# A change to a kernel

A Trainium2 kernel in Tile. Each change is traced through the code before it is run; then its result is given, and at the end why.

## The inputs

From the reference program:

~~~python
D_MODEL = 1024
BATCH = 1
SEQ = 1024
DEPTH = 1
CHUNK = 64
D_MIX = D_MODEL
N_GROUPS = 4
GW = D_MIX // N_GROUPS
HEAD_DIM = 64
N_HEADS_GROUP = GW // HEAD_DIM
ATTN_LEFT_CHUNKS = 8
N_BAND = ATTN_LEFT_CHUNKS + 1
REL_CLIP = 256
ATTN_SCALE = HEAD_DIM ** -0.5
NEG_INF = -1e30
RWKV_W_RANK = 32
RWKV_A_RANK = 32
RWKV_G_RANK = 64
RWKV_GN_EPS = HEAD_DIM * 1e-5
LRU_CONV = 4
LRU_C = 8.0
LRU_BLOCKS = N_HEADS_GROUP
LRU_BLOCK_DIM = GW // LRU_BLOCKS
ATTN_COLS = 3 * GW
HGRN_COLS = 4 * GW
RWKV_COLS = 3 * GW + RWKV_W_RANK + RWKV_A_RANK + RWKV_G_RANK
LRU_COLS = 2 * GW
D_IN = ATTN_COLS + HGRN_COLS + RWKV_COLS + LRU_COLS
MLP_HIDDEN = 4 * D_MODEL
RMS_EPS = 1e-6
kernel_name = 'hybrid_chunk_causal_block'
~~~

The reference program's inputs, by name, type and shape:

~~~text
x: float32 [1, 1024, 1024]
norm_mix_pre: float32 [1, 1024]
norm_mix_post: float32 [1, 1024]
norm_mlp_pre: float32 [1, 1024]
norm_mlp_post: float32 [1, 1024]
w_in: float32 [1, 1024, 3200]
w_out: float32 [1, 1024, 1024]
attn_rel_bias: float32 [1, 4, 513]
hgrn_lb_logits: float32 [1, 256]
hgrn_norm: float32 [1, 256]
rwkv_mu: float32 [1, 896]
rwkv_w0: float32 [1, 256]
rwkv_w2: float32 [1, 32, 256]
rwkv_a0: float32 [1, 256]
rwkv_a2: float32 [1, 32, 256]
rwkv_g2: float32 [1, 64, 256]
rwkv_k_k: float32 [1, 256]
rwkv_k_a: float32 [1, 256]
rwkv_r_k: float32 [1, 4, 64]
rwkv_ln_w: float32 [1, 256]
rwkv_ln_b: float32 [1, 256]
lru_conv_w: float32 [1, 4, 256]
lru_conv_b: float32 [1, 256]
lru_wa: float32 [1, 4, 64, 64]
lru_ba: float32 [1, 256]
lru_wx: float32 [1, 4, 64, 64]
lru_bx: float32 [1, 256]
lru_lambda: float32 [1, 256]
mlp_w1: float32 [1, 1024, 4096]
mlp_w2: float32 [1, 4096, 1024]
~~~

## The kernel

This version passes the check below. Parts that the changes do not touch are left out, as marked.

~~~python
import math
from contextlib import ExitStack
import concourse.bass as bass
import concourse.tile as tile
from concourse import mybir
from concourse._compat import with_exitstack
F32 = mybir.dt.float32
F32R = mybir.dt.float32r
BF16 = mybir.dt.bfloat16
I32 = mybir.dt.int32
AF = mybir.ActivationFunctionType
ALU = mybir.AluOpType
AX = mybir.AxisListType
MULT, ADD, SUB, MAX, MIN = ALU.mult, ALU.add, ALU.subtract, ALU.max, ALU.min
PSUM = bass.MemoryType.PSUM
DRAM = bass.MemoryType.DRAM
P = 128
D = 1024
SEQ = 1024
TH = 512
NK = 8
NHID = 32
NA, NB, NC, ND = 18, 11, 5, 5
PB = {"fm": 2, "pa": 2, "py": 1, "pb": 2, "ph": 1}
CH = 64
RMS_EPS = 1e-6
GN_EPS = 64 * 1e-5
GELU_C = math.sqrt(2.0 / math.pi)
DECAY_C = math.exp(-0.5)
PRIO_UP = 400
NFILL = 3
NWR, NHL, NHO, NS1, NHL2, NY = 4, 6, 4, 4, 3, 4
GROUPS = (1, 3, 4, 4, 4)
ORDER = ("RALH", "RHAL")
PRIO = {"p1": 700, "R0": 0, "A0": 0, "L0": 0, "H0": 0, "R1": 200, "A1": 0, "L1": 200, "H1": 0}
LEVELS = (32, 16, 8, 4, 2, 1)
VEC = {}
_n = 0
for _name, _w in (("g_pre", 8), ("g_mlp", 8), ("mu", 7), ("w0", 2), ("a0", 2), ("k_k", 2), ("k_a", 2),
                  ("cw", 8), ("cb", 2), ("ba", 2), ("bx", 2), ("lam", 2)):
    VEC[_name] = _n
    _n += _w
NVEC = _n
W_LO, W_K, W_R, W_V = 2560, 2048, 1792, 2304
H_Q, H_F, H_I, H_G = 768, 1024, 1280, 1536
A_Q, A_K, A_V = 0, 256, 512
L_X, L_G = 2688, 2944
def win_groups():
    fm = [W_LO, W_K, W_K + P, W_R, W_R + P, W_V, W_V + P, H_F, H_F + P, H_Q, H_Q + P]
    out = [(c, P) for c in fm]
    out += [(H_I, 256), (H_G, 256)]
    out += [(c, P) for c in (A_K, A_K + P, A_Q, A_Q + P)]
    out += [(A_V, 256)]
    out += [(c, P) for c in (L_X, L_X + P, L_G, L_G + P)]
    return out
@with_exitstack
def body(ctx: ExitStack, tc: tile.TileContext, A: dict, out: bass.AP, dbg=None, stop_after=None):
    nc = tc.nc
    V, S, G, T = nc.vector, nc.scalar, nc.gpsimd, nc.tensor
    const = ctx.enter_context(tc.tile_pool(name="const", bufs=1))
    dram = ctx.enter_context(tc.tile_pool(name="dram", bufs=1, space=DRAM))
    small = ctx.enter_context(tc.tile_pool(name="small", bufs=2))
    uid = [0]
    def nm(base):
        uid[0] += 1
        return f"{base}_{uid[0]}"
    def bank(name, tag="pa"):
        return psp.tile([P, 512], F32, tag=tag, name=nm(name), bufs=PB[tag])
    def load(name, shape, pool=const):
        t = pool.tile(shape, F32, tag=name, name=name)
        nc.sync.dma_start(t[:], A[name])
        return t
    vecs = const.tile([P, NVEC], F32, tag="vecs", name="vecs")
    ident = const.tile([P, P], F32, tag="ident", name="ident")
    ones = const.tile([P, P], F32, tag="ones", name="ones")
    G.memset(ones[:], 1.0)
    bcol = const.tile([P, 4], F32, tag="bcol", name="bcol")
# ... lines 78 to 81 left out
    warm = const.tile([P, 1], F32, tag="warm", name="warm")
    S.activation(warm[:], bcol[:, 0:1], AF.Sqrt)
    B_EPS, B_LN, B_4EPS, B_GN = (bcol[:, i:i + 1] for i in range(4))
    def vec(name, i=0):
        c = VEC[name] + i
        return vecs[:, c:c + 1]
    consts = {}
    def load_consts():
# ... lines 90 to 95 left out
        lm8 = keep.tile([P, 6 * CH], mybir.dt.uint8, tag="lm8", name="lm8")
        V.tensor_copy(lm8[:], lm)
        consts["lmask"] = lm8
        om = keep.tile([P, 25], F32, tag="om", name="om")
        V.tensor_scalar(om[:, 0:7], vecs[:, VEC["mu"]:VEC["mu"] + 7], -1.0, 1.0, MULT, ADD)
        V.tensor_scalar(om[:, 9:11], vecs[:, VEC["k_k"]:VEC["k_k"] + 2], -1.0, None, MULT)
        for i, name in ((13, "bx"), (15, "k_k"), (17, "k_a"), (21, "w0"), (23, "a0")):
            V.tensor_scalar(om[:, i:i + 2], vecs[:, VEC[name]:VEC[name] + 2], 0.5, None, MULT)
        V.tensor_scalar(om[:, 19:21], om[:, 17:19], -1.0, 1.0, MULT, ADD)
        consts["om"] = om
    def wload(src, eng=None):
        wp = wpool[0]
        raw = wp.tile([P, 1024], F32, tag="wr", name=nm("wr"), bufs=2)
        nc.sync.dma_start(raw[:], src)
        hi = wp.tile([P, 1024], F32R, tag="wh", name=nm("wh"))
        S.copy(hi[:], raw[:])
        lo = wp.tile([P, 1024], F32R, tag="wl", name=nm("wl"))
        (eng or G).tensor_tensor(lo[:], raw[:], hi[:].bitcast(F32), SUB)
        return hi, lo
    def split(eng_lo, hi, lo, src, scale=None):
        S.copy(hi, src)
        eng_lo.tensor_tensor(lo, src, hi.bitcast(F32), SUB)
    part1 = ctx.enter_context(ExitStack())
    wpool = [part1.enter_context(tc.tile_pool(name="wp", bufs=2))]
    psp_ = ctx.enter_context(ExitStack())
    psp = psp_.enter_context(tc.tile_pool(name="psp", bufs=1, space=PSUM))
    hp = part1.enter_context(tc.tile_pool(name="hp", bufs=8))
    ma = part1.enter_context(tc.tile_pool(name="ma", bufs=2))
    right = ctx.enter_context(ExitStack())
    keep = right.enter_context(tc.tile_pool(name="keep", bufs=1, side="right"))
    mx = right.enter_context(tc.tile_pool(name="mx", bufs=2, side="right"))
    def u(name, dt=F32):
        return ma.tile([P, 512], dt, tag="ua", name=nm(name), bufs=NA)
    def u3(name, w, dt=F32):
        return ma.tile([P, 512 // w, w], dt, tag="ua", name=nm(name), bufs=NA)
    def ub(name, dt=F32):
        return mx.tile([P, 512], dt, tag="ub", name=nm(name), bufs=NB)
    def uc(name, dt=F32):
        return mx.tile([P, 512], dt, tag="uc", name=nm(name), bufs=NC)
    def ud(name, dt=F32):
        return mx.tile([P, 512], dt, tag="ud", name=nm(name), bufs=ND)
    def ud3(name, w, dt=F32):
        return mx.tile([P, 512 // w, w], dt, tag="ud", name=nm(name), bufs=ND)
    def ub3(name, w, dt=F32):
        return mx.tile([P, 512 // w, w], dt, tag="ub", name=nm(name), bufs=NB)
    def w4(name, shape):
        return mx.tile(shape, F32, tag="w4", name=nm(name), bufs=2)
    early = {}
    lastc = keep.tile([P, 7], F32, name="lastc")
    cum_dummy = None
    x3c = [keep.tile([P, 3], F32, name=f"x3c{j}") for j in range(2)]
    hlast = [keep.tile([P, 1], F32, name=f"hlast{j}") for j in range(2)]
    kk = [keep.tile([P, SEQ], F32, name=f"kk{j}") for j in range(2)]
    vv = keep.tile([P, NK, 256], F32, name="vv")
    sp8 = keep.tile([P, 4], F32, name="sp8")
    zqs = [keep.tile([P, 4, 2, CH], F32, name=f"zq{i}") for i in range(2)]
    rs1 = keep.tile([P, 4], F32, name="rs1")
    hS = [keep.tile([P, CH], F32, name=f"hS{j}") for j in range(2)]
# ... lines 154 to 158 left out
    x1d = dram.tile([SEQ, D], F32, name="x1d")
    mixd = [dram.tile([NK, P, TH], F32, name=f"mixd{i}") for i in range(2)]
    def norm_split(hf, xs, rb):
        hs = []
        for k in range(NK):
            h = xs(k)
            V.scalar_tensor_tensor(h[:], h[:], vec("g_pre", k), rb[:], MULT, MULT)
            hi = hp.tile([P, TH], F32R, tag="hh", name=nm("hh"))
            lo = hp.tile([P, TH], F32R, tag="hl", name=nm("hl"), bufs=10)
            split(V, hi[:], lo[:], h[:])
            hs.append((hi, lo))
        return hs
    def xload(hf, k):
        h = hp.tile([P, TH], F32, tag="hl", name=nm("xT"), bufs=10)
        nc.sync.dma_start(h[:], A["xT"][:, k, hf * TH:(hf + 1) * TH])
        return h
    def inv_rms(pss, rs):
        S.activation(rs[:], pss, AF.Sqrt, bias=B_EPS, scale=1.0 / D)
        V.reciprocal(rs[:], rs[:])
    def spread(rs):
        rb = bank("rb", "fm")
        for t in range(4):
            dg = small.tile([P, P], F32, tag="pdg", name=nm("pdg"))
            V.tensor_scalar(dg[:], ident[:], rs[:, t:t + 1], None, MULT)
            T.matmul(rb[:, t * P:(t + 1) * P], ones[:], dg[:], start=True, stop=True)
        return rb
    def prep0():
        xs, sqs = [], []
# ... lines 187 to 200 left out
        rs = small.tile([P, 4], F32, tag="prs", name=nm("prs"))
# ... lines 202 to 205 left out
    def stats1():
        ss = small.tile([P, 4], F32, tag="prs", name=nm("prs"))
        for t in range(4):
            xt = wpool[0].tile([P, 1024], F32, tag="wr", name=nm("xsq"), bufs=2)
            nc.sync.dma_start(xt[:], A["x"][TH + t * P:TH + (t + 1) * P, :])
            S.activation(xt[:], xt[:], AF.Square, accum_out=ss[:, t:t + 1])
        inv_rms(ss[:], rs1)
    def prep1():
        xs = {k: xload(1, k) for k in range(2)}
        def get(k):
            h = xs[k]
            if k > 0 and k + 1 < NK:
                xs[k + 1] = xload(1, k + 1)
            return h
        return norm_split(1, get, spread(rs1))
    def proj_fm(hs, col):
        wh, wl = early.pop(col) if col in early else wload(wsrc[col][0])
        ps = bank("fm", "fm")
        for k in range(NK):
            hi, lo = hs[k]
            ks = slice(k * P, (k + 1) * P)
            T.matmul(ps[:], wh[:, ks], hi[:], start=(k == 0), stop=False)
            T.matmul(ps[:], wh[:, ks], lo[:], start=False, stop=False)
            T.matmul(ps[:], wl[:, ks], hi[:], start=False, stop=(k == NK - 1))
        return ps
# ... lines 231 to 246 left out
    def mask(i):
        return consts["masks"][:, i * P:(i + 1) * P]
    def c3(ap, t=CH):
        return ap.rearrange("p (c t) -> p c t", t=t)
    rw_state = {}
    def rwkv_shift(hf, ps, j, name):
        om = consts["om"]
        tmp = u("shtmp")
        S.activation(tmp[:], ps[:], AF.Identity, scale=om[:, j:j + 1])
        xs = u(name)
        V.scalar_tensor_tensor(xs[:, 1:TH], ps[:, 0:TH - 1], vec("mu", j), tmp[:, 1:TH], MULT, ADD)
        if hf == 0:
            V.tensor_copy(xs[:, 0:1], tmp[:, 0:1])
            V.tensor_copy(lastc[:, j:j + 1], ps[:, TH - 1:TH])
        else:
            V.scalar_tensor_tensor(xs[:, 0:1], lastc[:, j:j + 1], vec("mu", j), tmp[:, 0:1], MULT, ADD)
        return xs
    def rwkv(hf, hs):
# ... lines 265 to 272 left out
        al, be, kt, rt, vt = [], [], [], [], []
        pbon = bank("pbon")
        lam = small.tile([P, 2, 8], F32, tag="lam", name=nm("lam"))
        for j in range(2):
# ... lines 277 to 287 left out
            E = u("E")
# ... lines 289 to 307 left out
            n2 = small.tile([P, 8], F32, tag="n2", name=nm("n2"))
# ... lines 309 to 341 left out
        bon = small.tile([P, 16], F32, tag="bon", name=nm("bon"))
        S.copy(bon[:], pbon[:, 0:16])
        def prod(lh, rh, uu, p, name):
            ps = bank(name)
            for i in range(2):
                for j in range(2):
                    q = i * 2 + j
                    tsl = slice((2 * uu + i) * P, (2 * uu + i + 1) * P)
                    T.matmul(ps[:, q * P:(q + 1) * P], lh[j][64 * p:64 * p + 64, tsl],
                             rh[j][64 * p:64 * p + 64, tsl], start=True, stop=True)
            return ps[:].rearrange("p (n t) -> p n t", t=P)
# ... lines 353 to 363 left out
        d1 = dram.tile([64, 32, 32], F32, tag="d1", name=nm("d1"), bufs=2)
        d2 = dram.tile([2, 64, 32, 32], F32, tag="d2", name=nm("d2"), bufs=2)
# ... lines 366 to 371 left out
        X = u3("X", 16)
# ... lines 373 to 389 left out
        XT = w4("XT", [P, 16, CH])
# ... lines 391 to 410 left out
        p2 = bank("p2")
# ... lines 412 to 420 left out
        st = small.tile([P, 16, 6], F32, tag="st", name=nm("st"), bufs=1)
        mv = small.tile([P, 16, 2], F32, tag="mv", name=nm("mv"), bufs=1)
        for uu in range(2):
            for i in range(2):
# ... lines 425 to 445 left out
                Rs = mx.tile([P, 256], F32, tag="Rs", name=nm("Rs"), bufs=2)
                Us = mx.tile([P, 256], F32, tag="Us", name=nm("Us"), bufs=2)
# ... lines 448 to 451 left out
                for cc in range(2):
# ... lines 453 to 462 left out
                    if Sbd is not None:
# ... lines 464 to 468 left out
                        SL = mx.tile([P, 2, P], F32, tag="SL", name=nm("SL"), bufs=1)
# ... lines 470 to 486 left out
                    Sn = mx.tile([P, 2, P], F32, tag="Sbd", name=nm("Sbd"), bufs=2)
# ... lines 488 to 506 left out
        rstd = small.tile([P, 16], F32, tag="grs", name=nm("grs"), bufs=1)
# ... lines 508 to 533 left out
    def to_mix(y, hf, f0, tile2k, ptag):
        for j in range(2):
            pm = bank("pm", ptag)
            for t in range(4):
                T.transpose(pm[:, t * P:(t + 1) * P], y[t // 2][:, t % 2, j * P:(j + 1) * P], ident[:])
            m = tile2k("mx")
            S.copy(m[:], pm[:])
            nc.sync.dma_start(mixd[hf][f0 + j], m[:])
    def hgrn(hf, hs):
        lmask = consts["lmask"][:]
        fq, pfs = [], []
        kp = mx.tile([P, 2, 512], F32, tag="kp", name=nm("kp"), bufs=1)
# ... lines 546 to 579 left out
        for j in range(2):
# ... lines 581 to 619 left out
            dots = small.tile([P, 4, 2], F32, tag="dots", name=nm("dots"))
# ... lines 621 to 623 left out
            lamz = small.tile([P, 8], F32, tag="lamz", name=nm("lamz"))
# ... lines 625 to 668 left out
            ms = small.tile([P, 8], F32, tag="hms", name=nm("hms"))
# ... lines 670 to 683 left out
    def attention(hf, hs):
# ... lines 685 to 697 left out
        for h in range(4):
# ... lines 699 to 701 left out
            bias = mx.tile([P, 640], F32, tag="bias", name=nm("bias"), bufs=1)
            nc.sync.dma_start(bias[:], A["abias"][h])
            for t in range(4):
# ... lines 705 to 709 left out
                sc = mx.tile([P, 640], F32, tag="sc", name=nm("sc"), bufs=2)
                stat = small.tile([P, 4], F32, tag="stat", name=nm("stat"), bufs=4)
# ... lines 712 to 724 left out
                pt = mx.tile([P, 5, P], F32, tag="pt", name=nm("pt"), bufs=2)
# ... lines 726 to 743 left out
    def lru_setup():
        lam = vecs[:, VEC["lam"]:VEC["lam"] + 2]
        w = [keep.tile([P, 2], F32, name=f"lw{i}") for i in range(4)]
# ... lines 747 to 761 left out
    def lru(hf, hs):
        om = consts["om"]
        st = []
        cvp = mx.tile([P, 2, TH], F32, tag="cvp", name=nm("cvp"), bufs=1)
        for j in range(2):
# ... lines 767 to 777 left out
            for i in range(2):
# ... lines 779 to 781 left out
                if i == 0:
                    e = uc("le")
                    V.tensor_scalar(e[:], pg[:], vec("ba", j), 0.0, ADD, MIN)
                    S.activation(e[:], e[:], AF.Exp)
                    S.activation(g[:], pg[:], AF.Abs, bias=vec("ba", j))
                    S.activation(g[:], g[:], AF.Tanh, scale=0.5)
                    V.scalar_tensor_tensor(g[:], g[:], 1.0, e[:], ADD, MULT)
                else:
                    S.activation(g[:], pg[:], AF.Tanh, scale=0.5, bias=om[:, 13 + j:14 + j])
                pgs.append(g)
            gr, gi = pgs
            V.scalar_tensor_tensor(gi[:], gi[:], 1.0, cv, ADD, MULT)
            th = uc("lth")
            S.activation(th[:], gr[:], AF.Tanh, scale=sp8[:, j:j + 1])
            a = gr
            S.activation(a[:], gr[:], AF.Exp, scale=sp8[:, 2 + j:3 + j])
            S.activation(cv, a[:], AF.Square)
            V.scalar_tensor_tensor(cv, cv, 1.0, th[:], ADD, MULT)
            st.append((a, gi, cv))
        S.activation(cvp[:], cvp[:], AF.Sqrt, scale=0.25)
        for j in range(2):
            a, gi, sq = st[j]
            V.tensor_tensor(gi[:], gi[:], sq, MULT)
            V.tensor_tensor_scan(sq, a[:], gi[:], 0.0 if hf == 0 else hlast[j][:], MULT, ADD)
            if hf == 0:
                G.tensor_copy(hlast[j][:], sq[:, TH - 1:TH])
        for j in range(2):
            pg = proj_fm(hs, L_G + j * P)
            a, w, hh = st[j]
            S.activation(w[:], pg[:], AF.Square)
            V.tensor_scalar(w[:], w[:], GELU_C * 0.044715, GELU_C, MULT, ADD)
            V.tensor_tensor(w[:], w[:], pg[:], MULT)
# ... lines 814 to 818 left out
            nc.sync.dma_start(mixd[hf][6 + j], hh)
    gm = []
    def out_load(hf):
        mhl = []
        for k in range(NK):
            m = hp.tile([P, TH], F32, tag="hl", name=nm("mraw"), bufs=10)
            nc.sync.dma_start(m[:], mixd[hf][k])
            hi = hp.tile([P, TH], F32R, tag="hh", name=nm("mh"))
            lo = hp.tile([P, TH], F32R, tag="hl", name=nm("ml"), bufs=10)
            split(V, hi[:], lo[:], m[:])
            mhl.append((hi, lo))
        return mhl
    def out_mm(hf, mhl):
        if hf == 0:
            for n in range(2):
                gm.append(u("gpost"))
                nc.sync.dma_start(gm[n][:], A["gpost"][:, n * 512:(n + 1) * 512])
        ss = small.tile([P, 4, 2], F32, tag="oss", name=nm("oss"))
        ys = {}
        for n in range(2):
            pss = [bank("po", "fm" if t < 2 else "pa") for t in range(4)]
            for k2 in range(4):
                wh, wl = wload(A["wout"][n, k2], V if hf else G)
                for t in range(4):
                    for c in range(2):
                        k = 2 * k2 + c
                        hi, lo = mhl[k]
                        tsl = slice(t * P, (t + 1) * P)
                        cs = slice(c * 512, (c + 1) * 512)
                        T.matmul(pss[t][:], hi[:, tsl], wh[:, cs], start=(k == 0), stop=False)
                        T.matmul(pss[t][:], hi[:, tsl], wl[:, cs], start=False, stop=False)
                        T.matmul(pss[t][:], lo[:, tsl], wh[:, cs], start=False, stop=(k == NK - 1))
            for t in range(4):
                y = u("yo")
                S.activation(y[:], pss[t][:], AF.Square, accum_out=ss[:, t, n:n + 1])
                if n == 0:
                    V.tensor_copy(y[:], pss[t][:])
                ys[t, n] = (y, y if n == 0 else pss[t])
        return ys, ss
    def residual(hf, ys, ss):
        rs = small.tile([P, 4], F32, tag="ors", name=nm("ors"))
        V.tensor_tensor(rs[:], ss[:, :, 0], ss[:, :, 1], ADD)
        inv_rms(rs[:], rs)
        s2 = small.tile([P, 4, 2], F32, tag="oss", name=nm("oss"))
        for t in range(4):
            r = slice(hf * TH + t * P, hf * TH + (t + 1) * P)
            for n in (1, 0):
                ns = slice(n * 512, (n + 1) * 512)
                y, src = ys[t, n]
                xt = u("xres")
                nc.sync.dma_start(xt[:], A["x"][r, ns])
                V.scalar_tensor_tensor(y[:], src[:], rs[:, t:t + 1], gm[n][:], MULT, MULT)
                (V if n else G).tensor_tensor(y[:], y[:], xt[:], ADD)
                nc.sync.dma_start(x1d[r, ns], y[:])
                S.activation(xt[:], y[:], AF.Square, accum_out=s2[:, t, n:n + 1])
        r2 = small.tile([P, 4], F32, tag="mrs", name=nm("mrs"))
        V.tensor_tensor(r2[:], s2[:, :, 0], s2[:, :, 1], ADD)
        inv_rms(r2[:], r2)
        for t in range(4):
            for n in range(2):
                y = ys[t, n][0]
                if n:
                    V.tensor_scalar(y[:], y[:], r2[:, t:t + 1], None, MULT)
                else:
                    S.mul(y[:], y[:], r2[:, t:t + 1])
    def part2():
        right.close()
        pw1 = ctx.enter_context(tc.tile_pool(name="pw1", bufs=1, side="right", reuse_waits="tile"))
        ctx2 = ctx.enter_context(ExitStack())
        pb0 = ctx2.enter_context(tc.tile_pool(name="pb0", bufs=1, side="right", reuse_waits="tile"))
        raw0_ = ctx2.enter_context(ExitStack())
        praw0 = raw0_.enter_context(tc.tile_pool(name="praw0", bufs=1, side="right", reuse_waits="tile"))
        raw0 = [praw0.tile([P, TH], F32, name=f"raw0{k}") for k in range(NK)]
        B1 = [(pb0.tile([P, TH], F32R, name=f"b1h{k}"), pb0.tile([P, TH], F32R, name=f"b1l{k}")) for k in range(NK)]
        def raw(name):
            return pw1.tile([P, 1024], F32, tag="wr", name=nm(name), bufs=NWR)
        nhl = [0]
        hl2 = []
        def hl(name):
            nhl[0] += 1
            if hl2 and nhl[0] % (NHL + NHL2) >= NHL:
                t = hl2[0].tile([P, 2, 512], F32R, tag="hl2", name=nm(name), bufs=NHL2)
            else:
                t = pw1.tile([P, 2, 512], F32R, tag="hl", name=nm(name), bufs=NHL)
            return t
        def parts(src, name, eng):
            t = hl(name)
            S.copy(t[:, 0, :], src)
            eng.tensor_tensor(t[:, 1, :], src, t[:, 0, :].bitcast(F32), SUB)
            return t[:, 0, :], t[:, 1, :]
        hd = [dram.tile([2, P, SEQ], F32, name=f"hd{p}") for p in range(NHID // 2)]
        def mm1(ps, w, b, start, stop):
            wh, wl = w
            for k in range(4):
                ks = slice(k * P, (k + 1) * P)
                bh, bl = b[k]
                T.matmul(ps[:], wh[:, ks], bh[:], start=(start and k == 0), stop=False, skip_group_check=True)
                T.matmul(ps[:], wh[:, ks], bl[:], start=False, stop=False, skip_group_check=True)
                T.matmul(ps[:], wl[:, ks], bh[:], start=False, stop=(stop and k == 3), skip_group_check=True)
        def relu2(dst, src):
            S.activation(dst, src, AF.Relu)
            S.activation(dst, dst, AF.Square)
        def ho(name):
            return pw1.tile([P, 512], F32, tag="ho", name=nm(name), bufs=NHO)
        def put(p, i, j, h):
            nc.sync.dma_start(hd[p][i, :, j * 512:(j + 1) * 512], h[:])
        def up_first(p):
            r0 = raw("w1")
            nc.sync.dma_start(r0[:], A["w1"][2 * p])
            w = [parts(r0[:, i * 512:(i + 1) * 512], "w11", G) for i in range(2)]
            a = bankm("pa_")
            mm1(a, w[0], B1[0:4], True, True)
            s1 = pw1.tile([P, 512], F32, tag="s1", name=nm("s1"), bufs=NS1)
            S.copy(s1[:], a[:])
            return r0, a, s1, w[1]
        def up_c11(p, a, w):
            mm1(a, w, B1[4:8], False, True)
            h = ho("ho")
            S.activation(h[:], a[:], AF.Relu)
            V.scalar_tensor_tensor(h[:], a[:], 0.0, h[:], MAX, MULT)
            put(p, 0, 0, h)
        def up_rest(p, r0, a, s1, w12, Bt):
            B22, T1, T2, T3, T4 = Bt
            r1 = raw("w1")
            nc.sync.dma_start(r1[:], A["w1"][2 * p + 1])
            A11, A12, A21, A22 = r0[:, 0:512], r0[:, 512:], r1[:, 0:512], r1[:, 512:]
            sa = psc.tile([P, 512], F32, tag="sa", name=nm("sa"), bufs=2)
            G.tensor_tensor(sa[:], A21, A22, ADD)
            c = bankm("pc_")
            mm1(c, parts(sa[:], "s1", G), T1, True, True)
            s5 = psc.tile([P, 512], F32, tag="s5", name=nm("s5"), bufs=2)
            S.copy(s5[:], c[:])
            V.tensor_tensor(sa[:], sa[:], A11, SUB)
            b = bankm("pb_")
            mm1(b, parts(sa[:], "s2", G), T2, True, True)
            s6 = psc.tile([P, 512], F32, tag="s6", name=nm("s6"), bufs=2)
            V.tensor_tensor(s6[:], s1[:], b[:], ADD)
            V.tensor_tensor(A21, A11, A21, SUB)
            d = bankm("pd_")
            mm1(d, parts(A21, "s3", G), T3, True, True)
            V.tensor_tensor(s5[:], s5[:], d[:], ADD)
            if p >= NFILL:
                up_c11(p, a, w12)
            V.tensor_tensor(A12, A12, sa[:], SUB)
            mm1(c, parts(A12, "s4", V), B22, False, True)
            h = ho("ho")
            V.tensor_tensor(h[:], s6[:], c[:], ADD)
            relu2(h[:], h[:])
            put(p, 0, 1, h)
            mm1(d, parts(A22, "w22", V), T4, False, True)
            for j, z in enumerate((d, s5)):
                h = ho("ho")
                V.tensor_tensor(h[:], s6[:], z[:], ADD)
                relu2(h[:], h[:])
                put(p, 1, j, h)
# ... lines 974 to 976 left out
        def h2t(ys, k, newbank):
            ps = newbank("h2")
            for t in range(4):
                T.transpose(ps[:, t * P:(t + 1) * P], ys[t, k // 4][0][:, (k % 4) * P:(k % 4 + 1) * P], ident[:])
            return ps
        for k in range(NK):
            ps = h2t(y0, k, lambda n: bank(n, "pb"))
            S.mul(raw0[k][:], ps[:], vec("g_mlp", k))
            S.copy(B1[k][0][:], raw0[k][:])
            V.scalar_tensor_tensor(B1[k][1][:], ps[:], vec("g_mlp", k), B1[k][0][:].bitcast(F32), MULT, SUB)
        y1, ss1 = out_mm(1, m1)
        residual(1, y1, ss1)
        psp_.close()
        ps2 = ctx.enter_context(tc.tile_pool(name="ps2", bufs=1, space=PSUM, reuse_waits="tile"))
        def bankm(name):
            return ps2.tile([P, 512], F32, tag="m", name=nm(name), bufs=8)
        fst = []
        def fill(p):
            fst.append(up_first(p))
            up_c11(p, fst[p][1], fst[p][3])
        with tc.high_priority(offset=PRIO_UP):
            for p in range(NFILL):
                fill(p)
        part1.close()
        pb1_ = ctx2.enter_context(ExitStack())
        pb1 = pb1_.enter_context(tc.tile_pool(name="pb1", bufs=1, reuse_waits="tile"))
        raw1_ = pb1_.enter_context(ExitStack())
        praw1 = raw1_.enter_context(tc.tile_pool(name="praw1", bufs=1, reuse_waits="tile"))
        raw1 = [praw1.tile([P, TH], F32, name=f"raw1{k}") for k in range(NK)]
        Bt = [[(pb1.tile([P, TH], F32R, name=f"bt{i}h{k}"), pb1.tile([P, TH], F32R, name=f"bt{i}l{k}"))
               for k in range(4)] for i in range(5)]
        def bsplit(i, k, src, eng):
            split(eng, Bt[i][k][0][:], Bt[i][k][1][:], src)
        for k in range(4):
            g0, g1 = vec("g_mlp", k), vec("g_mlp", k + 4)
            b12, b22 = raw1[k][:], raw1[k + 4][:]
            b11, b21 = raw0[k][:], raw0[k + 4][:]
            pt = h2t(y1, k, bankm)
            S.mul(b12, pt[:], g0)
            V.scalar_tensor_tensor(b11, pt[:], g0, b11, MULT, SUB)
            bsplit(1, k, b11, V)
            pt = h2t(y1, k + 4, bankm)
            S.mul(b22, pt[:], g1)
            V.scalar_tensor_tensor(b11, pt[:], g1, b11, MULT, SUB)
            bsplit(2, k, b11, G)
        for k in range(4):
            b12, b22 = raw1[k][:], raw1[k + 4][:]
            b11, b21 = raw0[k][:], raw0[k + 4][:]
            G.tensor_tensor(b12, b22, b12, SUB)
            bsplit(3, k, b12, V)
            bsplit(0, k, b22, G)
            V.tensor_tensor(b11, b21, b11, SUB)
            bsplit(4, k, b11, V)
        raw1_.close()
        raw0_.close()
        psc = pb1_.enter_context(tc.tile_pool(name="psc", bufs=1, reuse_waits="tile"))
        for p in range(NHID // 2):
            if p < NFILL:
                up_rest(p, *fst[p], Bt)
            else:
                up_rest(p, *up_first(p), Bt)
        ctx2.close()
        p2 = ctx.enter_context(tc.tile_pool(name="p2", bufs=1, reuse_waits="tile"))
        hl2.append(p2)
        acc = [[p2.tile([P, 512], F32, name=f"acc{i}{t}") for t in range(4)] for i in range(7)]
        nraw = [0]
        def raw2(name):
            i = nraw[0] // 4 % (NY + 1)
            nraw[0] += 1
            if i == 0:
                return raw(name)
            return p2.tile([P, 1024], F32, tag="wr2", name=nm(name), bufs=4 * NY)
        def tsum(name):
            return p2.tile([P, 512], F32, tag="ts", name=nm(name), bufs=8)
        def group(g, ps_, last):
            ab = []
            for p in ps_:
                a0, a1, b0, b1 = (raw2(n) for n in ("ha", "ha", "wb", "wb"))
                nc.sync.dma_start(a0[:], hd[p][0])
                nc.sync.dma_start(a1[:], hd[p][1])
                nc.sync.dma_start(b0[:], A["w2"][2 * p])
                nc.sync.dma_start(b1[:], A["w2"][2 * p + 1])
                lo, hi = slice(0, 512), slice(512, 1024)
                ab.append(dict(A11=a0[:, lo], A21=a0[:, hi], A12=a1[:, lo], A22=a1[:, hi],
                               B11=b0[:, lo], B12=b0[:, hi], B21=b1[:, lo], B22=b1[:, hi]))
            def tt(eng, q, o, x, y, op):
                if o not in q:
                    q[o] = tsum(o)[:]
                eng.tensor_tensor(q[o], q[x], q[y], op)
            order = (0, 1, 4, 5, 2, 6, 3) if last else (0, 4, 5, 6, 1, 2, 3)
            for i in order:
                banks = [bankm("q") for _ in range(4)]
                for n, (p, q) in enumerate(zip(ps_, ab)):
                    if i == 4:
                        tt(V, q, "S", "A21", "A22", ADD)
                        tt(V, q, "T", "B12", "B11", SUB)
                    elif i == 5:
                        tt(V, q, "S", "S", "A11", SUB)
                        tt(V, q, "T", "B22", "T", SUB)
                    elif i == 6:
                        tt(V, q, "A21", "A11", "A21", SUB)
                        tt(V, q, "B12", "B22", "B12", SUB)
                    elif i == 2:
                        tt(V, q, "S", "A12", "S", SUB)
                    elif i == 3:
                        tt(V, q, "T", "B21", "T", SUB)
                    x, y = (("A11", "B11"), ("A12", "B21"), ("S", "B22"), ("A22", "T"), ("S", "T"), ("S", "T"),
                            ("A21", "B12"))[i]
                    ah, al = parts(q[x], "a2", G)
                    bh, bl = parts(q[y], "b2", ENGB[i])
                    for t in range(4):
                        tsl = slice(t * P, (t + 1) * P)
                        o = banks[t][:]
                        T.matmul(o, ah[:, tsl], bh, start=(n == 0), stop=False, skip_group_check=True)
                        T.matmul(o, ah[:, tsl], bl, start=False, stop=False, skip_group_check=True)
                        T.matmul(o, al[:, tsl], bh, start=False, stop=(n == len(ps_) - 1), skip_group_check=True)
                for t in range(4):
                    if g == 0:
                        S.copy(acc[i][t][:], banks[t][:])
                    else:
                        V.tensor_tensor(acc[i][t][:], acc[i][t][:], banks[t][:], ADD)
                if last:
                    finish(i)
        def add(t, o, x, y):
            V.tensor_tensor(acc[o][t][:], acc[x][t][:], acc[y][t][:], ADD)
        gmt = []
        def finish(i):
            if i == 0:
                m = raw("gmlp")
                nc.sync.dma_start(m[:], A["gmlp"])
                gmt.append(m)
            for t in range(4):
                if i == 1:
                    add(t, 1, 0, 1)
                elif i == 4:
                    pass
                elif i == 5:
                    add(t, 5, 5, 0)
                    add(t, 0, 5, 4)
                elif i == 2:
                    add(t, 2, 0, 2)
                    rows_out(t, acc[1][t], acc[2][t])
                elif i == 6:
                    add(t, 4, 6, 0)
                    add(t, 5, 5, 6)
                elif i == 3:
                    add(t, 3, 3, 5)
                    rows_out(4 + t, acc[3][t], acc[4][t])
        def rows_out(t, c0, c1):
            r = slice(t * P, (t + 1) * P)
            gm = gmt[0]
            ss = small.tile([P, 4], F32, tag="fss", name=nm("fss"), bufs=4)
            xt = raw("x1r")
            nc.sync.dma_start(xt[:], x1d[r, :])
            for n, c in ((1, c1), (0, c0)):
                ns = slice(n * 512, (n + 1) * 512)
                junk = tsum("junk")
                S.activation(junk[:], c[:], AF.Square, accum_out=ss[:, n:n + 1])
                V.tensor_tensor(c[:], c[:], gm[:, ns], MULT)
            V.tensor_tensor(ss[:, 2:3], ss[:, 0:1], ss[:, 1:2], ADD)
            S.activation(ss[:, 3:4], ss[:, 2:3], AF.Sqrt, bias=B_EPS, scale=1.0 / D)
            V.reciprocal(ss[:, 3:4], ss[:, 3:4])
            for n, c in ((1, c1), (0, c0)):
                ns = slice(n * 512, (n + 1) * 512)
                V.scalar_tensor_tensor(c[:], c[:], ss[:, 3:4], xt[:, ns], MULT, ADD)
                nc.sync.dma_start(out[r, ns], c[:])
        ENGB = (G, G, V, V, V, G, V)
        p = 0
        for g, n in enumerate(GROUPS):
            group(g, range(p, p + n), g == len(GROUPS) - 1)
            p += n
    def early_by(n):
        return tc.high_priority(offset=n) if n else ExitStack()
    for hf in range(2):
        if hf == 0:
# ... lines 1152 to 1154 left out
            for zq in zqs:
                G.memset(zq[:], 0.0)
        else:
            with early_by(PRIO["p1"]):
                hs = prep1()
# ... lines 1160 to 1167 left out
def pack(inputs):
# ... lines 1169 to 1175 left out
    tiles = []
    for c, w in win_groups():
        per = 1024 // w
        blk = w_in[:, c:c + w].reshape(NK // per, per, P, w).transpose(0, 2, 1, 3).reshape(NK // per, P, 1024)
        tiles.append(blk)
    a["win"] = np.concatenate(tiles, 0)
    fm = lambda v: v.reshape(-1, P).T
# ... lines 1183 to 1189 left out
    a["ident"] = np.eye(P, dtype=np.float32)
    t = np.arange(TH)
    a["cmask"] = np.broadcast_to((t % CH != 0).astype(np.float32), (P, TH))
    s_, t_ = np.meshgrid(np.arange(P), np.arange(P), indexing="ij")
    same = s_ // CH == t_ // CH
# ... lines 1195 to 1197 left out
    for h in LEVELS:
        m = (s_ // (2 * h) == t_ // (2 * h)) & (s_ % (2 * h) < h)
        lm.append(m.reshape(P, P // (2 * h), 2, h)[:, :, 1, :].reshape(P, CH))
    a["lmask"] = np.concatenate(lm, 1).astype(np.float32)
    half = np.zeros((P, 2), np.float32)
# ... lines 1203 to 1214 left out
    g = np.zeros((P, 4, P), np.float32)
    for i, nme in enumerate(("lru_wa", "lru_wx")):
        w = f[nme][0]
        for j in range(2):
# ... lines 1219 to 1221 left out
    rel = np.clip(np.arange(640)[None, :] - 512 - np.arange(P)[:, None], -256, 256) + 256
    ab = f["attn_rel_bias"][0][:, rel]
    ab[:, :CH, 576:] = -1e30
    ab[:, CH:, :CH] = -1e30
    a["abias"] = ab
    a["wout"] = f["w_out"][0].reshape(4, 2, P, 2, 512).transpose(3, 0, 2, 1, 4).reshape(2, 4, P, 1024)
    a["w1"] = f["mlp_w1"][0].reshape(NK, P, NHID, P).transpose(2, 1, 0, 3).reshape(NHID, P, 1024)
# ... lines 1229 to 1231 left out
def kernel(**inputs):
    import concourse.bacc as bacc
    from concourse.bass_utils import run_bass_kernel_spmd
    a = pack(inputs)
    nc = bacc.Bacc("TRN2", target_bir_lowering=False, num_devices=1)
    aps = {k: nc.dram_tensor(f"in_{k}_dram", v.shape, mybir.dt.from_np(v.dtype), kind="ExternalInput").ap()
           for k, v in a.items()}
    o = nc.dram_tensor("out_0_dram", (SEQ, D), F32, kind="ExternalOutput").ap()
    with tile.TileContext(nc) as tc:
        body(tc, aps, o)
    r = run_bass_kernel_spmd(nc, [{f"in_{k}_dram": v for k, v in a.items()}], core_ids=[0])
    return r.results[0]["out_0_dram"].reshape(1, SEQ, D)
~~~

## The check

Each version is built for the chip and then run in the instruction-level simulator with its race detector on. The run must end, and the outputs must be finite and agree with the reference within bounds. A version can fail by a data race, a semaphore race, a deadlock, NaN or inf, wrong values, a read of memory that it has not written, or a refusal by the build. The simulator fills memory that was never written with NaN and refuses most reads of bytes that still belong to an earlier tile. Tile gives a tile its slot at its first write; tiles of one tag take their slots in the order in which the code first writes them, while other ready work may be reordered; a deadlock over slots is found when the kernel is built. The race detector takes semaphore waits and drains, with what follows from them, as order. Queue order serves between TensorE's matmuls and transposes, except in the row-tile case below; on another engine it does not order a compute instruction's write after an earlier compute instruction's read, whatever the distance. It also counts as data races, when nothing orders them, two engines on one PSUM bank and 32-partition quadrant, reads included; two matmuls from different row tiles of one tiling mode into one bank and quadrant; and two Pool instructions in which different Q7 cores both read or both write the same 16 partitions, the cores being counted from each operand's start partition. A wait on an engine's compute instruction covers its earlier compute instructions. Most reads of SBUF or PSUM bytes last written under another tensor's name are refused, padding included.

## Change 1, to the kernel above

~~~diff
--- before.py
+++ after.py
@@ -30,7 +30,7 @@
 PRIO_UP = 400
 NFILL = 3
 NWR, NHL, NHO, NS1, NHL2, NY = 4, 6, 4, 4, 3, 4
-GROUPS = (1, 3, 4, 4, 4)
+GROUPS = (1, 3, 4, 4, 3)
 ORDER = ("RALH", "RHAL")
 PRIO = {"p1": 700, "R0": 0, "A0": 0, "L0": 0, "H0": 0, "R1": 200, "A1": 0, "L1": 200, "H1": 0}
 LEVELS = (32, 16, 8, 4, 2, 1)
@@ -860,13 +860,18 @@
         V.tensor_tensor(rs[:], ss[:, :, 0], ss[:, :, 1], ADD)
         inv_rms(rs[:], rs)
         s2 = small.tile([P, 4, 2], F32, tag="oss", name=nm("oss"))
+        xs = {}
+        for t in range(4):
+            for n in (1, 0):
+                xt = u("xres")
+                nc.sync.dma_start(xt[:], A["x"][hf * TH + t * P:hf * TH + (t + 1) * P, n * 512:(n + 1) * 512])
+                xs[t, n] = xt
         for t in range(4):
             r = slice(hf * TH + t * P, hf * TH + (t + 1) * P)
             for n in (1, 0):
                 ns = slice(n * 512, (n + 1) * 512)
                 y, src = ys[t, n]
-                xt = u("xres")
-                nc.sync.dma_start(xt[:], A["x"][r, ns])
+                xt = xs[t, n]
                 V.scalar_tensor_tensor(y[:], src[:], rs[:, t:t + 1], gm[n][:], MULT, MULT)
                 (V if n else G).tensor_tensor(y[:], y[:], xt[:], ADD)
                 nc.sync.dma_start(x1d[r, ns], y[:])
@@ -948,15 +953,18 @@
             mm1(c, parts(sa[:], "s1", G), T1, True, True)
             s5 = psc.tile([P, 512], F32, tag="s5", name=nm("s5"), bufs=2)
             S.copy(s5[:], c[:])
+            yield
             V.tensor_tensor(sa[:], sa[:], A11, SUB)
             b = bankm("pb_")
             mm1(b, parts(sa[:], "s2", G), T2, True, True)
             s6 = psc.tile([P, 512], F32, tag="s6", name=nm("s6"), bufs=2)
             V.tensor_tensor(s6[:], s1[:], b[:], ADD)
+            yield
             V.tensor_tensor(A21, A11, A21, SUB)
             d = bankm("pd_")
             mm1(d, parts(A21, "s3", G), T3, True, True)
             V.tensor_tensor(s5[:], s5[:], d[:], ADD)
+            yield
             if p >= NFILL:
                 up_c11(p, a, w12)
             V.tensor_tensor(A12, A12, sa[:], SUB)
@@ -965,6 +973,7 @@
             V.tensor_tensor(h[:], s6[:], c[:], ADD)
             relu2(h[:], h[:])
             put(p, 0, 1, h)
+            yield
             mm1(d, parts(A22, "w22", V), T4, False, True)
             for j, z in enumerate((d, s5)):
                 h = ho("ho")
@@ -1004,69 +1013,80 @@
         praw1 = raw1_.enter_context(tc.tile_pool(name="praw1", bufs=1, reuse_waits="tile"))
         raw1 = [praw1.tile([P, TH], F32, name=f"raw1{k}") for k in range(NK)]
         Bt = [[(pb1.tile([P, TH], F32R, name=f"bt{i}h{k}"), pb1.tile([P, TH], F32R, name=f"bt{i}l{k}"))
-               for k in range(4)] for i in range(5)]
+               for k in range(4)] for i in (1, 2, 3, 0, 4)]
+        Bt.insert(0, Bt.pop(3))
         def bsplit(i, k, src, eng):
             split(eng, Bt[i][k][0][:], Bt[i][k][1][:], src)
-        for k in range(4):
-            g0, g1 = vec("g_mlp", k), vec("g_mlp", k + 4)
-            b12, b22 = raw1[k][:], raw1[k + 4][:]
-            b11, b21 = raw0[k][:], raw0[k + 4][:]
+        kh = range(4)
+        b12, b22 = [z[:] for z in raw1[0:4]], [z[:] for z in raw1[4:8]]
+        b11, b21 = [z[:] for z in raw0[0:4]], [z[:] for z in raw0[4:8]]
+        for k in kh:
             pt = h2t(y1, k, bankm)
-            S.mul(b12, pt[:], g0)
-            V.scalar_tensor_tensor(b11, pt[:], g0, b11, MULT, SUB)
-            bsplit(1, k, b11, V)
+            V.scalar_tensor_tensor(b11[k], pt[:], vec("g_mlp", k), b11[k], MULT, SUB)
+            bsplit(1, k, b11[k], V if k % 2 else G)
+            S.mul(b12[k], pt[:], vec("g_mlp", k))
+        for k in kh:
             pt = h2t(y1, k + 4, bankm)
-            S.mul(b22, pt[:], g1)
-            V.scalar_tensor_tensor(b11, pt[:], g1, b11, MULT, SUB)
-            bsplit(2, k, b11, G)
-        for k in range(4):
-            b12, b22 = raw1[k][:], raw1[k + 4][:]
-            b11, b21 = raw0[k][:], raw0[k + 4][:]
-            G.tensor_tensor(b12, b22, b12, SUB)
-            bsplit(3, k, b12, V)
-            bsplit(0, k, b22, G)
-            V.tensor_tensor(b11, b21, b11, SUB)
-            bsplit(4, k, b11, V)
+            V.scalar_tensor_tensor(b11[k], pt[:], vec("g_mlp", k + 4), b11[k], MULT, SUB)
+            bsplit(2, k, b11[k], V if k % 2 else G)
+            S.mul(b22[k], pt[:], vec("g_mlp", k + 4))
+        for k in kh:
+            V.tensor_tensor(b12[k], b22[k], b12[k], SUB)
+            bsplit(3, k, b12[k], V if k % 2 else G)
+        for k in kh:
+            bsplit(0, k, b22[k], V if k % 2 else G)
+        for k in kh:
+            V.tensor_tensor(b11[k], b21[k], b11[k], SUB)
+            bsplit(4, k, b11[k], V if k % 2 else G)
         raw1_.close()
         raw0_.close()
         psc = pb1_.enter_context(tc.tile_pool(name="psc", bufs=1, reuse_waits="tile"))
-        for p in range(NHID // 2):
-            if p < NFILL:
-                up_rest(p, *fst[p], Bt)
-            else:
-                up_rest(p, *up_first(p), Bt)
+        gens = [up_rest(p, *fst[p], Bt) for p in range(2)]
+        while gens:
+            for x in list(gens):
+                if next(x, 1):
+                    gens.remove(x)
+        for p in range(2, NHID // 2):
+            for _ in up_rest(p, *(fst[p] if p < NFILL else up_first(p)), Bt):
+                pass
         ctx2.close()
-        p2 = ctx.enter_context(tc.tile_pool(name="p2", bufs=1, reuse_waits="tile"))
-        hl2.append(p2)
-        acc = [[p2.tile([P, 512], F32, name=f"acc{i}{t}") for t in range(4)] for i in range(7)]
+        p2s, p2h, p2r, p2a = (ctx.enter_context(tc.tile_pool(name=f"p2{x}", bufs=1, reuse_waits="tile"))
+                              for x in "shra")
+        hl2.append(p2h)
+        acc = [[p2a.tile([P, 512], F32, name=f"acc{i}{t}") for t in range(4)] for i in range(7)]
         nraw = [0]
         def raw2(name):
             i = nraw[0] // 4 % (NY + 1)
             nraw[0] += 1
             if i == 0:
                 return raw(name)
-            return p2.tile([P, 1024], F32, tag="wr2", name=nm(name), bufs=4 * NY)
+            return p2r.tile([P, 1024], F32, tag="wr2", name=nm(name), bufs=4 * NY)
         def tsum(name):
-            return p2.tile([P, 512], F32, tag="ts", name=nm(name), bufs=8)
+            return p2s.tile([P, 512], F32, tag="ts", name=nm(name), bufs=8)
+        def load4(p):
+            a0, a1, b0, b1 = (raw2(n) for n in ("ha", "ha", "wb", "wb"))
+            nc.sync.dma_start(a0[:], hd[p][0])
+            nc.sync.dma_start(a1[:], hd[p][1])
+            nc.sync.dma_start(b0[:], A["w2"][2 * p])
+            nc.sync.dma_start(b1[:], A["w2"][2 * p + 1])
+            lo, hi = slice(0, 512), slice(512, 1024)
+            return dict(A11=a0[:, lo], A21=a0[:, hi], A12=a1[:, lo], A22=a1[:, hi],
+                        B11=b0[:, lo], B12=b0[:, hi], B21=b1[:, lo], B22=b1[:, hi])
+        def mm2(o, x, y, t, start, stop):
+            (ah, al), (bh, bl) = x, y
+            tsl = slice(t * P, (t + 1) * P)
+            T.matmul(o[:], ah[:, tsl], bh, start=start, stop=False, skip_group_check=True)
+            T.matmul(o[:], ah[:, tsl], bl, start=False, stop=False, skip_group_check=True)
+            T.matmul(o[:], al[:, tsl], bh, start=False, stop=stop, skip_group_check=True)
+        def tt(eng, q, o, x, y, op):
+            if o not in q:
+                q[o] = tsum(o)[:]
+            eng.tensor_tensor(q[o], q[x], q[y], op)
         def group(g, ps_, last):
-            ab = []
-            for p in ps_:
-                a0, a1, b0, b1 = (raw2(n) for n in ("ha", "ha", "wb", "wb"))
-                nc.sync.dma_start(a0[:], hd[p][0])
-                nc.sync.dma_start(a1[:], hd[p][1])
-                nc.sync.dma_start(b0[:], A["w2"][2 * p])
-                nc.sync.dma_start(b1[:], A["w2"][2 * p + 1])
-                lo, hi = slice(0, 512), slice(512, 1024)
-                ab.append(dict(A11=a0[:, lo], A21=a0[:, hi], A12=a1[:, lo], A22=a1[:, hi],
-                               B11=b0[:, lo], B12=b0[:, hi], B21=b1[:, lo], B22=b1[:, hi]))
-            def tt(eng, q, o, x, y, op):
-                if o not in q:
-                    q[o] = tsum(o)[:]
-                eng.tensor_tensor(q[o], q[x], q[y], op)
-            order = (0, 1, 4, 5, 2, 6, 3) if last else (0, 4, 5, 6, 1, 2, 3)
-            for i in order:
+            ab = [load4(p) for p in ps_]
+            for i in (0, 1, 4, 5, 2, 6, 3) if last else (0, 4, 5, 6, 1, 2, 3):
                 banks = [bankm("q") for _ in range(4)]
-                for n, (p, q) in enumerate(zip(ps_, ab)):
+                for n, q in enumerate(ab):
                     if i == 4:
                         tt(V, q, "S", "A21", "A22", ADD)
                         tt(V, q, "T", "B12", "B11", SUB)
@@ -1082,69 +1102,55 @@
                         tt(V, q, "T", "B21", "T", SUB)
                     x, y = (("A11", "B11"), ("A12", "B21"), ("S", "B22"), ("A22", "T"), ("S", "T"), ("S", "T"),
                             ("A21", "B12"))[i]
-                    ah, al = parts(q[x], "a2", G)
-                    bh, bl = parts(q[y], "b2", ENGB[i])
+                    x, y = parts(q[x], "a2", G), parts(q[y], "b2", ENGB[i])
                     for t in range(4):
-                        tsl = slice(t * P, (t + 1) * P)
-                        o = banks[t][:]
-                        T.matmul(o, ah[:, tsl], bh, start=(n == 0), stop=False, skip_group_check=True)
-                        T.matmul(o, ah[:, tsl], bl, start=False, stop=False, skip_group_check=True)
-                        T.matmul(o, al[:, tsl], bh, start=False, stop=(n == len(ps_) - 1), skip_group_check=True)
+                        mm2(banks[t], x, y, t, n == 0, n == len(ab) - 1)
                 for t in range(4):
                     if g == 0:
                         S.copy(acc[i][t][:], banks[t][:])
                     else:
                         V.tensor_tensor(acc[i][t][:], acc[i][t][:], banks[t][:], ADD)
                 if last:
-                    finish(i)
-        def add(t, o, x, y):
-            V.tensor_tensor(acc[o][t][:], acc[x][t][:], acc[y][t][:], ADD)
-        gmt = []
-        def finish(i):
-            if i == 0:
-                m = raw("gmlp")
-                nc.sync.dma_start(m[:], A["gmlp"])
-                gmt.append(m)
-            for t in range(4):
-                if i == 1:
-                    add(t, 1, 0, 1)
-                elif i == 4:
-                    pass
-                elif i == 5:
-                    add(t, 5, 5, 0)
-                    add(t, 0, 5, 4)
-                elif i == 2:
-                    add(t, 2, 0, 2)
-                    rows_out(t, acc[1][t], acc[2][t])
-                elif i == 6:
-                    add(t, 4, 6, 0)
-                    add(t, 5, 5, 6)
-                elif i == 3:
-                    add(t, 3, 3, 5)
-                    rows_out(4 + t, acc[3][t], acc[4][t])
-        def rows_out(t, c0, c1):
-            r = slice(t * P, (t + 1) * P)
-            gm = gmt[0]
-            ss = small.tile([P, 4], F32, tag="fss", name=nm("fss"), bufs=4)
-            xt = raw("x1r")
-            nc.sync.dma_start(xt[:], x1d[r, :])
-            for n, c in ((1, c1), (0, c0)):
-                ns = slice(n * 512, (n + 1) * 512)
-                junk = tsum("junk")
-                S.activation(junk[:], c[:], AF.Square, accum_out=ss[:, n:n + 1])
-                V.tensor_tensor(c[:], c[:], gm[:, ns], MULT)
-            V.tensor_tensor(ss[:, 2:3], ss[:, 0:1], ss[:, 1:2], ADD)
-            S.activation(ss[:, 3:4], ss[:, 2:3], AF.Sqrt, bias=B_EPS, scale=1.0 / D)
-            V.reciprocal(ss[:, 3:4], ss[:, 3:4])
-            for n, c in ((1, c1), (0, c0)):
-                ns = slice(n * 512, (n + 1) * 512)
-                V.scalar_tensor_tensor(c[:], c[:], ss[:, 3:4], xt[:, ns], MULT, ADD)
-                nc.sync.dma_start(out[r, ns], c[:])
+                    for t in range(4):
+                        for o, x, y in SUMS[i]:
+                            G.tensor_tensor(acc[o][t][:], acc[x][t][:], acc[y][t][:], ADD)
+        SUMS = ((), ((1, 0, 1),), ((2, 0, 2),), ((3, 3, 5),), (), ((5, 5, 0), (0, 5, 4)), ((4, 6, 0), (5, 5, 6)))
+        CIJ = ((1, 2), (3, 4))
+        def rest(p):
+            q = load4(p)
+            gm = raw("gmlp")
+            nc.sync.dma_start(gm[:], A["gmlp"])
+            b = [[parts(q[f"B{k + 1}{j + 1}"], "b2", G) for k in range(2)] for j in range(2)]
+            for i in range(2):
+                a = [parts(q[f"A{i + 1}{k + 1}"], "a2", V) for k in range(2)]
+                for t in range(4):
+                    r = slice((4 * i + t) * P, (4 * i + t + 1) * P)
+                    ss = small.tile([P, 4], F32, tag="fss", name=nm("fss"), bufs=4)
+                    xt = raw("x1r")
+                    nc.sync.dma_start(xt[:], x1d[r, :])
+                    for j in range(2):
+                        c = acc[CIJ[i][j]][t]
+                        o = bankm("q")
+                        for k in range(2):
+                            mm2(o, a[k], b[j][k], t, k == 0, k == 1)
+                        V.tensor_tensor(c[:], c[:], o[:], ADD)
+                        junk = tsum("junk")
+                        S.activation(junk[:], c[:], AF.Square, accum_out=ss[:, j:j + 1])
+                        G.tensor_tensor(c[:], c[:], gm[:, j * 512:(j + 1) * 512], MULT)
+                    V.tensor_tensor(ss[:, 2:3], ss[:, 0:1], ss[:, 1:2], ADD)
+                    S.activation(ss[:, 3:4], ss[:, 2:3], AF.Sqrt, bias=B_EPS, scale=1.0 / D)
+                    V.reciprocal(ss[:, 3:4], ss[:, 3:4])
+                    for j in range(2):
+                        c = acc[CIJ[i][j]][t]
+                        ns = slice(j * 512, (j + 1) * 512)
+                        V.scalar_tensor_tensor(c[:], c[:], ss[:, 3:4], xt[:, ns], MULT, ADD)
+                        nc.sync.dma_start(out[r, ns], c[:])
         ENGB = (G, G, V, V, V, G, V)
         p = 0
         for g, n in enumerate(GROUPS):
             group(g, range(p, p + n), g == len(GROUPS) - 1)
             p += n
+        rest(p)
     def early_by(n):
         return tc.high_priority(offset=n) if n else ExitStack()
     for hf in range(2):
~~~

### Trace

1. Hunks in order.
   - `GROUPS`: last entry 4 to 3.
   - `residual`: eight `u("xres")` loads (tag `ua`, 18 slots) move ahead of the arithmetic.
   - `up_rest`: four `yield` lines make it a generator. It touches tags `wr`, `hl`, `m`, `sa`, `s5`, `s6`, `ho`.
   - `Bt`: creation order changes, then a `pop`/`insert`. The splits are regrouped, and some move to Pool.
   - Driver: generators for p=0 and p=1 run alternately; p=2..15 are drained one at a time.
   - `p2` becomes four pools; `load4`, `mm2` and `tt` are lifted out.
   - `finish`/`rows_out` become `SUMS` and `rest(p)`, with new matmuls for the last p.

2. `GROUPS` sums to 1+3+4+4+3 = 15, so the groups cover p=0..14 and `rest(15)` covers p=15. `NHID // 2` is 16, so every p is used once.

3. Do the hoisted `xres` tiles overfill `ua`? Live tiles are gm 2, y 8, xres 8, which is 18 = `NA`. For hf=1 the y0 tiles had their last read in the `h2t(y0, ...)` loop, traced before `out_mm(1, m1)`. The eight loads wait only on earlier tiles that finish by themselves. The `A["x"]` indices match the old `r` and `ns`. The count fits exactly.

4. `Bt`: tiles are created for i = 1,2,3,0,4. `Bt.pop(3)` removes the i=0 list and `insert(0, ...)` puts it first, giving 0,1,2,3,4. In the first loop the old `b12 = g*pt` and `b11 = g*pt - b11` are independent, so their swap is harmless. In the second, `b11 = g1*pt - b11` is T2, as before. `b12 = b22 - b12` reads both after they are written, and `b11 = b21 - b11` is last. The Pool splits read SBUF `b11[k]`, `b12[k]` and `b22[k]`, never PSUM. The values are unchanged.

5. Driver semantics: a bare `yield` gives None, so `next(x, 1)` is falsy and the generator stays. At the end it gives 1 and the generator is removed. The trace order is therefore gen0 segment 1, gen1 segment 1, gen0 segment 2, gen1 segment 2, and so on.

6. Do the slots of the shared tags bear that order? Psc tags first. `sa`, `s5` and `s6` have two slots each and each generator uses one of each, which is enough.

7. Tag `wr`, `NWR` = 4 slots. `fill(p)` for p=0,1,2 runs `r0 = raw("w1")`, so three tiles are taken, and each is returned in `fst` and read again in `up_rest` through `A11` and `A12`.
   - Slot 1: r0 of p=0.
   - Slot 2: r0 of p=1.
   - Slot 3: r0 of p=2.
   - Gen0 segment 1, `r1 = raw("w1")`: slot 4.
   - Gen1 segment 1, `r1 = raw("w1")`: a fifth tile, which needs one of these four released.

8. When can each be released?
   - r0 of p=0: its last access is `parts(A12, "s4", V)`, gen0 segment 4.
   - r1 of p=0: `parts(A22, "w22", V)`, gen0 segment 5.
   - r0 of p=1: gen1 segment 4.
   - r0 of p=2: `up_rest(2, ...)`, traced after both generators.

   The earliest release is thus gen0 segment 4. Before the change, all of `up_rest(0)` preceded the fifth `raw`, so slots 1 and 4 were freed by then.

9. Can gen0 run ahead to segment 4 while the r1 DMA of p=1 waits for a slot? Other ready work may be reordered, so V operations that open no new tile, such as `V.tensor_tensor(sa[:], sa[:], A11, SUB)`, are not themselves held. But the last reads of A12 are inside `parts`: `S.copy(t[:, 0, :], src)` is the first write of a new `hl` tile, and the low part fills the same tile. First writes within one tag keep code order.

10. The `hl` order in code:
   - gen0 segment 1, `parts(sa[:], "s1", G)`
   - gen1 segment 1, `parts(sa[:], "s1", G)`
   - gen0 segment 2, "s2"
   - gen1 segment 2, "s2"
   - "s3" twice
   - gen0 segment 4, "s4"

   `hl2` is still empty here, since `hl2.append(p2h)` comes after `ctx2.close()`. All of these therefore use the single tag `hl`.

   Gen1's "s1" tile copies its `sa`, written by `G.tensor_tensor(sa[:], A21, A22, ADD)`. There A21 and A22 are halves of gen1's r1, the tile without a slot. So gen0's "s2" and "s4" first writes cannot come before it.

11. The cycle: r1 (p=1) needs the slot of r0 (p=0). That release needs the "s4" copy of gen0. That copy's `hl` tile stands behind gen1's "s1" `hl` tile, which needs `sa` (p=1), which needs r1 (p=1).

   A second closure exists through PSUM. Gen1's `c = bankm("pc_")` precedes gen0's `b = bankm("pb_")` in tag `m`, and its first matmul needs the same blocked parts. Free slots in `hl` (6) or banks (8) do not help, because first-write order holds them.

   Could the high-priority fills free a slot? They only finish the `up_first` and `up_c11` uses; `fst` keeps each r0 for `up_rest`. The cycle stands on any schedule.

12. Remaining places, `rest(15)`: `nraw` is 60, and `60 // 4 % 5` is 0, so all four loads use `raw`, filling `wr`. `gm` and `xt` then need two more. The four `b` parts are the last reads of b0 and b1 and use only `hl`/`hl2`, so those two slots free themselves. After that `xt` rotates through one slot. No cycle is seen there.

13. `rest` values: `CIJ` maps C11, C12, C21, C22 to acc 1, 2, 3, 4, as the old `rows_out` did. The old `finish` sums reappear in `SUMS` with the same operands and order. `c` adds A_i1·B_1j + A_i2·B_2j, with `start` at k=0 and `stop` at k=1, in a fresh `bankm` tile. The Pool operations in `SUMS` and the `gm` product touch SBUF only. The four `p2` pools hold the same tags and sizes as one did.

14. Weighing: the residual hoist, `Bt` order and final product hold on the printed lines. The two interleaved generators ask for a fifth `wr` tile while all four slots are held by tiles whose release stands behind it. This does not depend on timing, and a cycle over slots is found at build, before any race or value could appear. The forecast is a deadlock.

Verdict before the run: it deadlocks (chance of passing: 4 in 100).

### Result

The version deadlocked.

~~~text
DeadlockException: Deadlock detected!
Tile w1_1227_6962 (needed by I-6963, InstDMACopy from kernel.py::948) is waiting for a slot of tag 'wr' of pool 'pw1' (bufs=4); all of that tag's slots are held by w1_1196_6657, w1_1202_6696, w1_1208_6735, w1_1222_6940.
If the tiles on a line above must be live at the same time, raise bufs= for their tag or give some of them another tag.
  line 1246, in kernel: with tile.TileContext(nc) as tc:
~~~

## Trying a fix

Steps 7 to 11 found this: w1_1227_6962 is p=1's `r1`, at line 948; w1_1196_6657, w1_1202_6696 and w1_1208_6735 are the three filled `r0` tiles, w1_1222_6940 is p=0's `r1`. Two fills suffice; a fifth 4 KiB slot strains a p2 phase already at 204 KiB.

~~~diff
--- before.py
+++ after.py
@@ -29,5 +29,5 @@
 DECAY_C = math.exp(-0.5)
 PRIO_UP = 400
-NFILL = 3
+NFILL = 2
 NWR, NHL, NHO, NS1, NHL2, NY = 4, 6, 4, 4, 3, 4
 GROUPS = (1, 3, 4, 4, 3)
~~~

With two fills, the `r0` and `r1` tiles of p=0 and p=1 take exactly four `wr` slots; p=2 calls `up_first` only after both generators, and `up_c11` follows from the same constant. The pair needs six of eight banks at most, and no pool grows. The priority region shrinks, which shifts the schedule. The remaining risk is a fault later in the code, in `rest` or the four p2 pools, that the deadlock hid. Chance of passing: 83 in 100.

The patched version passed the check.

The run confirms that four `wr` slots carry both generators and shows no second fault behind the deadlock; the patched version was not run on a chip. The patch cures the fault for the check by holding one `r0` fewer. It keeps the interleaving and gives up the third high-priority fill. The 204 KiB counts the tags of `pw1` and the p2 pools alone. No hunk was tested by itself.

## Why change 1 failed

The rule that decides the case is the stated one that tiles of one tag are first written in code order. It keeps gen0's "s4" tile in `hl` behind gen1's "s1" tile, which needs the missing `r1`. The message names the tag and its holders; the `hl` link is read from the code. Before the change, all of `up_rest(0)` came before p=1's `r1`, so its two `wr` slots came free first.

On a chip. The build stops while the instructions are being ordered, so no program exists and nothing reaches a chip.

The trace in hindsight. The forecast was right, and by the real cause. Steps 7 and 8 decided it, and steps 9 to 11 closed the cycle through tag `hl`.

One claim in step 11 is false: "A second closure exists through PSUM". The release of p=0's `r0` needs the `S.copy` and the low-part subtraction of `parts(A12, "s4", V)`. Neither reads or writes a bank, and `A12` is reduced by `sa`, not by the product in `b`. Gen0's "s2" and "s3" tiles may stay held by matmuls that wait for a bank, but the six `hl` slots have room for them. Only the `hl` order closes the cycle.

Step 12 is right that no cycle arises in `rest(15)`, but "After that `xt` rotates through one slot" holds only for `i` = 0. The "a2" parts of `i` = 1 are the last reads of `a0` and `a1`, so their two `wr` slots can serve `xt` as well from there on.

The patched version passed with the residual hoist, the new `Bt` order and `rest` in it, which agrees with steps 3, 4, 12 and 13 for the whole, though not hunk by hunk.

To carry over. When sequential calls become interleaved generators, count the slots of each shared tag at every `yield`, including tiles handed in from earlier fills. Then check whether the first release stands behind the blocked tile in another tag's first-write order.
